# A change to a kernel

A Trainium2 kernel in Tile for eight cores. Each change is traced through the code before it is run; then its result is given, and at the end why.

## The inputs

From the reference program:

~~~python
D_MODEL = 1024
BATCH = 1
SEQ = 256
DEPTH = 2
CTX_LEN = 256
GRID_W = 64
EPS = 1e-6
N_HEADS = 8
HEAD_DIM = 64
V_DIM = 2 * HEAD_DIM
Q_WIDTH = N_HEADS * 2 * HEAD_DIM
K_WIDTH = N_HEADS * 2 * HEAD_DIM
V_WIDTH = N_HEADS * V_DIM
ATTN_WIDTH = V_WIDTH
Q_BLOCK = 128
ROPE_THETA = 10000.0
AXIS_DIM = HEAD_DIM // 2
ROPE_PAIRS = AXIS_DIM // 2
POOL_WINDOWS = (2, 4, 8, 16)
POOL_GROUPS = len(POOL_WINDOWS)
POOL_WIDTH = 512
POOL_GROUP_DIM = POOL_WIDTH // POOL_GROUPS
N_BRANCHES = 2
OFF_POOL = 0
OFF_Q = OFF_POOL + POOL_WIDTH
OFF_K = OFF_Q + Q_WIDTH
OFF_V = OFF_K + K_WIDTH
OFF_G = OFF_V + V_WIDTH
IN_WIDTH = OFF_G + N_BRANCHES * D_MODEL
D_FF = 2752
N_EXPERTS = 8
TOP_K = 2
D_FF_EXPERT = 1408
N_DENSE = (DEPTH + 1) // 2
N_MOE = DEPTH // 2
kernel_name = "hybrid_pool_diffattn_moe_dit"
_drawn_inputs = setup_float32
def setup_float32(seed: int = 0) -> dict:
    key = jax.random.key(0)
    ks = iter(jax.random.split(key, 32))
    def nrm(shape, scale):
        return jax.random.normal(next(ks), shape, jnp.float32) * scale
    D = D_MODEL
    return {
        "x": nrm((BATCH, SEQ, D), 1.0),
        "c": nrm((BATCH, D), 1.0),
        "ctx": nrm((BATCH, CTX_LEN, D), 1.0),
        "c_ctx": nrm((D,), 1.0),
        "w_mod": nrm((DEPTH, D, 6 * D), 0.5 * D ** -0.5),
        "b_mod": nrm((DEPTH, 6 * D), 0.02),
        "norm1_g": 1.0 + nrm((DEPTH, D), 0.02),
        "norm2_g": 1.0 + nrm((DEPTH, D), 0.02),
        "w_in": nrm((DEPTH, D, IN_WIDTH), D ** -0.5),
        "pool_w": nrm((DEPTH, POOL_GROUPS, POOL_GROUP_DIM, POOL_GROUP_DIM), POOL_GROUP_DIM ** -0.5),
        "pool_scale": 1.0 + nrm((DEPTH, POOL_WIDTH), 0.1),
        "lam_q1": nrm((DEPTH, HEAD_DIM), 0.1),
        "lam_k1": nrm((DEPTH, HEAD_DIM), 0.1),
        "lam_q2": nrm((DEPTH, HEAD_DIM), 0.1),
        "lam_k2": nrm((DEPTH, HEAD_DIM), 0.1),
        "subln_g": 1.0 + nrm((DEPTH, V_DIM), 0.02),
        "w_pool_proj": nrm((DEPTH, POOL_WIDTH, D), POOL_WIDTH ** -0.5),
        "w_attn_proj": nrm((DEPTH, ATTN_WIDTH, D), ATTN_WIDTH ** -0.5),
        "w_out": nrm((DEPTH, D, D), D ** -0.5),
        "ffn_w1": nrm((N_DENSE, D, D_FF), D ** -0.5),
        "ffn_w3": nrm((N_DENSE, D, D_FF), D ** -0.5),
        "ffn_w2": nrm((N_DENSE, D_FF, D), D_FF ** -0.5),
        "router_w": nrm((N_MOE, D, N_EXPERTS), D ** -0.5),
        "moe_w1": nrm((N_MOE, N_EXPERTS, D, D_FF_EXPERT), D ** -0.5),
        "moe_w3": nrm((N_MOE, N_EXPERTS, D, D_FF_EXPERT), D ** -0.5),
        "moe_w2": nrm((N_MOE, N_EXPERTS, D_FF_EXPERT, D), D_FF_EXPERT ** -0.5),
        "final_g": 1.0 + nrm((D,), 0.02),
    }
def setup_float32(seed=0):
    import zlib
    import numpy as np
    out = dict(_drawn_inputs(seed))
    spreads = {}
    factors = {'norm1_g': 5.57,
     'norm2_g': 3.097,
     'lam_q1': 5.113,
     'lam_k1': 5.009,
     'lam_q2': 5.644,
     'lam_k2': 5.085,
     'subln_g': 7.727,
     'final_g': 2.796}
    for name, (base, spread) in spreads.items():
        noise = np.random.default_rng([zlib.crc32(name.encode()), seed]).standard_normal(out[name].shape)
        drawn = base * np.exp(spread * noise) if base else spread * noise
        out[name] = __import__('jax').numpy.asarray(drawn.astype(out[name].dtype))
    for name, factor in factors.items():
        out[name] = (out[name] * factor).astype(out[name].dtype)
    return out
def setup_inputs():
    return {k: jnp.asarray(v).astype(jnp.bfloat16) for k, v in setup_float32(0).items()}
~~~

## The kernel

This version passes the check below. Parts that the changes do not touch are left out, as marked.

~~~python
import math
import ml_dtypes
import numpy as np
import concourse.bass as bass
import concourse.tile as tile
from concourse import mybir
AF = mybir.ActivationFunctionType
ALU = mybir.AluOpType
AX = mybir.AxisListType
BF = mybir.dt.bfloat16
F32 = mybir.dt.float32
HF = mybir.dt.float16
# ... lines 13 to 32 left out
def _tables():
    bf = ml_dtypes.bfloat16
    t = {}
    t["ident"] = np.eye(128, dtype=np.float32).astype(bf)
    t["identf"] = np.eye(128, dtype=np.float32)
# ... lines 38 to 55 left out
    t["onehot"] = oh
    bp = np.zeros((4, 256, 256), np.float32)
    for g, w in enumerate((2, 4, 8, 16)):
        for q in range(256):
            lo, hi = max(0, q - w // 2), min(256, q + w // 2)
            bp[g, lo:hi, q] = 1.0 / (hi - lo)
# ... lines 62 to 68 left out
PR = {'Qatt00': 3,
# ... lines 70 to 90 left out
 'cols': 1,
# ... lines 92 to 96 left out
 'hC': -2,
 'hL': -1,
# ... lines 99 to 106 left out
 'mod0b': 1.3,
 'mod1': 1.3,
 'moe': 1.5,
 'nlam': 0.5,
 'own0': -1.5,
 'own1': -2,
# ... lines 113 to 139 left out
GO = ['Learly', 'Lwout0', 'Lpool1', 'Lwap0', 'Lffn', 'Lmisc0', 'Lg0', 'Lm3a', 'Lmod0', 'Lwout1', 'Lpool0', 'Lwin1g', 'Lwap1', 'Lmod1', 'Lm1b',
 'Lwin1k', 'Lm1a', 'Lmisc1', 'Lm2', 'Lm3b']
class _Plan:
    XLAT = 2.6
    def __init__(self, issue):
        self.eng = {"pe": 0.0, "dve": 0.0, "act": 0.0, "pool": 0.0}
# ... lines 146 to 154 left out
    def op(self, e, c, inst, reads=(), writes=()):
        st = self.eng[e]
# ... lines 157 to 169 left out
        self.eng[e] = end
# ... lines 171 to 181 left out
    def exchange(self, us, dst, src):
        st = max(self.whole.get(src.tensor.name, self.cur) + 0.1, self.eng["pool"])
        self.eng["pool"] = st + 0.1
# ... lines 185 to 200 left out
    def free(self, *ps):
        self.banks += [(self.cur, p) for p in ps]
# ... lines 203 to 245 left out
    def fill(self, until):
        gap = until - self.eng["pe"]
        n = min(12, int(0.3 * gap / 0.27)) if gap > 1.5 else 0
        for _ in range(n if n >= 2 else 0):
            self.cur, self.cure = self.eng["pe"], "pe"
            self.warm()
    def run(self):
        while self.tasks:
            best = None
            for k in self.tasks:
# ... lines 256 to 258 left out
                now = self.eng["pe"]
# ... lines 260 to 281 left out
class _Eng:
    def __init__(self, plan, eng, name):
        self._p, self._e, self._n = plan, eng, name
    def __getattr__(self, nm):
        f = getattr(self._e, nm)
        def g(*a, **k):
# ... lines 288 to 311 left out
            else:
                half = nm in ("tensor_scalar", "tensor_copy") and all(k[q].dtype in (BF, HF) for q in ("out", "in0", "in_") if q in k)
# ... lines 314 to 321 left out
def kernel(tc, ins, outs):
# ... lines 323 to 326 left out
    with ExitStack() as st:
        W = st.enter_context(tc.sbuf_pool(name="wts", bufs=1))
        A = st.enter_context(tc.sbuf_pool(name="act", bufs=2))
        PS = st.enter_context(tc.psum_pool(name="ps", bufs=1))
        def load(dst, src, after=None, eng=None):
            d = (eng or nc.sync).dma_start(out=dst, in_=src)
            if after is not None:
                tc.add_manual_dep(d.ins, after.ins.name, mybir.DependencyInfo(mybir.DependencyClass.Sync, mybir.DependencyReason.DATA), reason="load order")
            return d
        P = _Plan(load)
        P.order = lambda a, b: tc.add_manual_dep(a.ins, b.ins.name, mybir.DependencyInfo(mybir.DependencyClass.NoSync, mybir.DependencyReason.DATA), reason="plan order")
        TE, DV, AC, GP = (_Eng(P, e, n) for e, n in ((nc.tensor, "pe"), (nc.vector, "dve"), (nc.scalar, "act"), (nc.gpsimd, "pool")))
        P.banks = [(0.0, PS.tile([128, 512], F32, name=f"bank{i}")) for i in range(7)]
        wbank = PS.tile([128, 512], F32, name="wbank")
        P.xs = [(0.0, W.tile([128, 8, 256], HF, name=f"xbuf{i}")) for i in range(6)]
        big = [W.tile([128, 8, 256], HF, name=f"big{i}") for i in range(2)]
        cnt = [0]
        def uid(b):
            cnt[0] += 1
            return f"{b}{cnt[0]}"
        def ps1():
            return P.banks.pop(0)[1]
        wtile = lambda shape, dt, name: W.tile(shape, dt, name=uid(name))
        identf = W.tile([128, 128], F32, name="identf")
        load(identf[:], tabs["identf"][:, :])
        rowa = W.tile([2, 128], BF, name="rowa")
        load(rowa[0:1, :], ins["c_ctx"].rearrange("(o p) -> o p", o=1), eng=nc.scalar)
# ... lines 354 to 368 stand in the diff
        win = [W.tile([128, 8, 704], BF, name=f"win{l}", tag=f"win{l}") for l in range(2)]
        def win_chunks(l, nms, split=2):
            o_ = []
            for nm in nms:
                o, c, w = COLS[nm]
                n = 8 // split
                for i in range(split):
                    o_.append([(win[l][:, i * n : i * n + n, o : o + w], ins["w_in"][l][i * n * 128 : (i + 1) * n * 128, bass.ds(pid * w + c, w)].rearrange("(k p) c -> p k c", p=128))])
            return o_
        ident = W.tile([128, 128], BF, name="ident")
        identh = W.tile([128, 128], HF, name="identh")
        identr = W.tile([128, 128], FR, name="identr")
        perm = W.tile([128, 128], BF, name="perm")
        permr = W.tile([128, 128], FR, name="permr")
        ropec = W.tile([128, 256], F32, name="ropec")
        ropes = W.tile([128, 256], F32, name="ropes")
        bpool = W.tile([128, 2, 256], BF, name="bpool")
        onehot = W.tile([128, 8], F32, name="onehot")
        xown_t = W.tile([128, 4, 128], BF, name="xown_t")
        lamr = W.tile([1, 4, 2, 64], BF, name="lamr")
        for ch in win_chunks(0, "k", 2):
            load(*ch[0])
        onesf = W.tile([128, 128], F32, name="onesf")
        DV.memset(onesf[:], 1.0)
        onesb = W.tile([128, 128], BF, name="onesb")
        DV.memset(onesb[:], 1.0)
        wsrc = W.tile([128, 512], BF, name="wsrc")
        DV.memset(wsrc[:], 0.0)
        mhalf = W.tile([128, 4], F32, name="mhalf")
        DV.memset(mhalf[:], -0.5)
        half = W.tile([128, 1], F32, name="half")
        DV.memset(half[:], 0.5)
        warm = W.tile([1, 1], F32, name="warm")
        AC.activation(out=warm[:], in_=mhalf[0:1, 0:1], func=AF.Exp)
        P.warm = lambda: TE.matmul(wbank[:], lhsT=wsrc[:, 0:128], rhs=wsrc[:], start=True, stop=True)
        P.cur, P.cure, P.dma_free = 3.4, "", 7.6
# ... lines 405 to 411 stand in the diff
        def proj_loads(l, part):
            if part == 0:
                poolw[l] = W.tile([128, 4, 128], BF, name=f"poolw{l}", tag="poolw")
                wpp[l] = W.tile([128, 4, 128], BF, name=f"wpp{l}", tag="wpp")
                psc[l] = W.tile([4, 128], BF, name=f"psc{l}")
                return [
                    [(poolw[l][:], ins["pool_w"][l].rearrange("g c d -> c g d")), (psc[l][:], ins["pool_scale"][l].rearrange("(g p) -> g p", p=128))],
                    [(wpp[l][:], col("w_pool_proj", l))],
                ]
            lst, nm = ((wap, "w_attn_proj"), (wout, "w_out"))[part - 1]
            t = W.tile([128, 8, 128], BF, name=f"{nm}{l}", tag=nm)
            lst[l] = t
            return [[(t[:, i * 4 : i * 4 + 4], col(nm, l)[:, i * 4 : i * 4 + 4])] for i in range(2)]
        w13 = W.tile([128, 2, 8, 344], BF, name="w13", tag="w13")
        w2 = W.tile([128, 3, 1024], BF, name="w2")
        blk = W.tile([128, 128], F32, name="blk")
        rw = W.tile([128, 8], BF, name="rw")
        iota = W.tile([128, 256], F32, name="iota")
        tri = W.tile([128, 128], BF, name="tri")
        fg = W.tile([128, 256], BF, name="fg")
        def misc0():
            o_ = [[(xown_t[:, 2 * s : 2 * s + 2, :], ins[nm][0][:, bass.ds(pid * 128, 128)].rearrange("(t p) c -> p t c", p=128)) for s, nm in enumerate(("ctx", "x"))]]
            return o_
        def ffn_loads():
            o_ = []
            for i, nm in enumerate(("ffn_w1", "ffn_w3")):
                src = ins[nm][0].rearrange("(k p) c -> p k c", p=128)
                o_ += [[(w13[:, i, 2 * h : 2 * h + 2], src[:, 2 * h : 2 * h + 2])] for h in range(4)]
            o_ += [[(w2[:, k, :], ins["ffn_w2"][0, k * 128 : k * 128 + 128, :])] for k in range(2)]
            o_.append([(w2[0:88, 2, :], ins["ffn_w2"][0, 256:344, :])])
            return o_
        def wmod_loads(l, c0, c1):
            if l == 1:
                wmod[1] = W.tile([128, 6144], BF, name="wmod1", tag="m2")
            return [[(wmod[l][:, c : c + 1024], ins["w_mod"][l][:, c : c + 1024])] for c in range(c0, c1, 1024)]
        def misc1():
            return [[(rw[:], ins["router_w"][0][bass.ds(pid * 128, 128), :]), (blk[:], tabs["blk"][:, :]), (iota[:], tabs["iota"][:, :]), (tri[:], tabs["tri"][:, :])]
                    + [(fg[k4 * 32 : k4 * 32 + 32], ins["final_g"].rearrange("(k c) -> k c", k=4)[k4 : k4 + 1, :].to_broadcast([32, 256])) for k4 in range(4)]]
        MW = (768, 640)
        m1, m3, m2 = [0, 0], [0, 0], [0]
        def moe_up(which, h):
            lst, nm, tags = ((m1, "moe_w1", ("wmod", "win1")), (m3, "moe_w3", ("win0", "w13")))[which]
            t = W.tile([128, 8, MW[h]], BF, name=uid("mw"), tag=tags[h])
            lst[h] = t
            src = ins[nm][0, 0].rearrange("(k p) c -> p k c", p=128)[:, :, h * 768 : h * 768 + MW[h]]
            return [[(t[:, kk : kk + 1, :], src[:, kk : kk + 1, :])] for kk in range(8)]
        def moe_down():
            t = W.tile([128, 11, 1024], BF, name="m2", tag="m2")
            m2[0] = t
            src = ins["moe_w2"][0, 0].rearrange("(k p) c -> p k c", p=128)
            return [[(t[:, a : a + 1, :], src[:, a : a + 1, :])] for a in range(0, 11)]
        def early_loads():
# ... lines 464 to 466 left out
            o_[2] += [(lamr[:, i], ins[nm][:, :].unsqueeze(0)) for i, nm in enumerate(("lam_q1", "lam_k1", "lam_q2", "lam_k2"))]
            o_.append([(onehot[:], tabs["onehot"][bass.ds(pid, 1)].rearrange("o p c -> (o p) c")), (bpool[:], tabs["bpool"][bass.ds(pid2, 1)].rearrange("o (t p) c -> p (o t) c", p=128))])
            return o_
        P.groups = [
            ("Learly", (), early_loads),
            ("Lg0", (), lambda: win_chunks(0, ("gp", "ga"))),
            ("Lmisc0", (), misc0),
# ... lines 474 to 478 left out
            ("Lmod1", ("hC", "hL"), lambda: wmod_loads(1, 0, 6144)),
# ... lines 480 to 486 left out
            ("Lm1a", ("mod0b",), lambda: moe_up(0, 0)),
            ("Lm3b", ("ffn0", "ffn1", "bias0"), lambda: moe_up(1, 1)),
            ("Lm2", ("mod1",), moe_down),
            ("Lm1b", ("z1all",), lambda: moe_up(0, 1)),
        ]
        P.groups.sort(key=lambda g: GO.index(g[0]) if g[0] in GO else 99)
        names = ("C", "L")
        def rsqrt(dst, src, mul, w):
            t = A.tile([128, 4], F32, name="rsq", tag="rsq", bufs=6)
            DV.tensor_scalar(out=t[:, 0:w], in0=src, scalar1=mul, scalar2=EPS, op0=ALU.mult, op1=ALU.add)
            GP.tensor_tensor(out=dst, in0=t[:, 0:w], in1=mhalf[:, 0:w], op=ALU.pow)
        def exch(dst, src, stream, us, **kw):
            with tc.collective(replica_groups=GROUPS, shared_outs=[dst], sems=1, stream=stream) as cc:
                (recv,) = cc.sems
                inc = cc.remote_dma_broadcast_einops(dst, src, remote_sem=recv, **kw)
                cc.wait_inc(recv, inc, acquire=[dst])
            P.exchange(us, dst, src)
        def gather(dst, src, stream, us=1.46):
            exch(dst, src, stream, us, repeat="R p f -> S p R f")
        def a2a(dst, src, stream, us=1.46):
            exch(dst, src, stream, us, rearrange="R p S f -> S p R f")
        def mm8(p, w, c0, cw, h):
            for k in range(8):
                TE.matmul(p, lhsT=w[:, k, c0 : c0 + cw], rhs=h[:, k, :], start=(k == 0), stop=(k == 7))
        pc = ps1()
        TE.matmul(pc[:, 0:2], lhsT=rowa[:], rhs=ident[0:2, 0:2], start=True, stop=True)
        ccol = wtile([128, 2], F32, "ccol")
        DV.tensor_copy(out=ccol[:], in_=pc[:, 0:2])
        P.free(pc)
        th = wtile([128, 2], F32, "th")
        AC.activation(out=th[:], in_=ccol[:], func=AF.Tanh, scale=0.5)
        sl = wtile([128, 2], F32, "sl")
        DV.scalar_tensor_tensor(out=sl[:], in0=th[:], scalar=1.0, in1=ccol[:], op0=ALU.add, op1=ALU.mult)
        DV.tensor_scalar(out=sl[:], in0=sl[:], scalar1=0.5, scalar2=None, op0=ALU.mult)
        sc = W.tile([128, 4], BF, name="sc")
        DV.tensor_copy(out=sc[:, 0:2], in_=sl[:])
# ... lines 523 to 529 stand in the diff
            mine = W.tile([128, n, 4], F32, name=f"modmine{l}{c0}")
            for a in range(0, n, 16):
                (p,) = yield 1
                for j in range(a, a + 16):
                    c = c0 + j
                    TE.matmul(p[:, 4 * (j - a) : 4 * (j - a) + 4], lhsT=wmod[l][:, c * 128 : c * 128 + 128], rhs=sc[:], start=True, stop=True)
                yield
                DV.tensor_copy(out=mine[:, a : a + 16], in_=p[:, 0:64].rearrange("p (j s) -> p j s", s=4))
                P.free(p)
                DV.tensor_tensor(out=ms[:, a : a + 16], in0=mine[:, a : a + 16, 0:2], in1=mine[:, a : a + 16, 2:4], op=ALU.add)
            x = yield "x4"
            al = x[:].rearrange("p r f -> p (r f)").bitcast(F32)[:, 0 : 16 * n].rearrange("p (r f) -> p r f", r=8)
            gather(al, ms[:].rearrange("p j s -> p (j s)"), f"mod{l}", 0.4)
            if c0 + l == 0:
                P.urgent("Learly")
            yield ("cols",)
            DV.reduce_sum(out=modt[l][:, c0:c1], in_=al.rearrange("p r (j s) -> p j s r", s=2), axis=AX.X)
            P.freex(x)
            bm = bcol[:, 48 * l + c0 : 48 * l + c1]
            DV.tensor_tensor(out=modt[l][:, c0:c1], in0=modt[l][:, c0:c1], in1=bm.unsqueeze(2).to_broadcast([128, n, 2]), op=ALU.add)
        def modpart(l, part, s):
            return modt[l][:, part * 8 : part * 8 + 8, s]
        xt = lambda i: early[:, i, :]
        rdg = [[None, None] for _ in range(4)]
        gs1 = [W.tile([128, 8], F32, name=f"gs1{s}") for s in range(2)]
        ss = W.tile([128, 4], F32, name="ss0")
        rs0 = W.tile([128, 4], F32, name="rs0")
        def stats0(s):
            for i in (2 * s, 2 * s + 1):
                junk = early[:, 8 + i % 2, :]
                if i % 2 == 0:
                    AC.activation(out=junk, in_=xt(i), func=AF.Square, accum_out=ss[:, i : i + 1])
                else:
                    DV.scalar_tensor_tensor(out=junk, in0=xt(i), scalar=1.0, in1=xt(i), op0=ALU.mult, op1=ALU.mult, accum_out=ss[:, i : i + 1])
            yield
# ... lines 565 to 584 stand in the diff
                DV.scalar_tensor_tensor(out=gs1[s][:], in0=modpart(0, 1, s), scalar=1.0, in1=cols[:, 0:8], op0=ALU.add, op1=ALU.mult)
            yield
        hT = big
        def htask(s):
            def evac(k2, p, t):
                for kk in range(2):
                    k = 2 * k2 + kk
                    sh = modpart(0, 0, s)[:, k : k + 1]
                    P.fork(t)
                    src = p[:, kk * 256 : kk * 256 + 256]
                    if (k2 + s) % 2 == 0:
                        AC.activation(out=hT[s][:, k, :], in_=src, func=AF.Identity, scale=gs1[s][:, k : k + 1], bias=sh)
                    else:
                        DV.tensor_scalar(out=hT[s][:, k, :], in0=src, scalar1=gs1[s][:, k : k + 1], scalar2=sh, op0=ALU.mult, op1=ALU.add)
                    r = P.join()
                P.free(p)
                return r
            todo = []
            for k2 in range(4):
                (p,) = yield 1
                for kk in range(2):
                    k = 2 * k2 + kk
                    for i in range(2):
                        for h in range(2):
                            c = kk * 256 + i * 128
                            TE.matmul(p[:, c : c + 128], lhsT=xt(2 * s + i)[:, k * 128 : k * 128 + 128], rhs=rdg[2 * s + i][h][:], start=(h == 0), stop=(h == 1))
                todo.append((k2, p, P.cur))
                if k2 == 1:
                    yield ("gs1",)
                if k2 >= 1:
                    evac(*todo.pop(0))
            yield
            P.cur = evac(*todo.pop(0))
        nlam = W.tile([128, 2], F32, name="nlam")
        subc = W.tile([128, 2], F32, name="subc")
        lam0 = [0.8 - 0.6 * math.exp(-0.3 * l) for l in range(2)]
        def lam_task():
            lp = A.tile([1, 2, 2, 64], F32, name="lp", bufs=1)
            lv = lamr[:].rearrange("o (a b) l d -> o a b l d", b=2)
            DV.tensor_tensor(out=lp[:], in0=lv[:, :, 0], in1=lv[:, :, 1], op=ALU.mult)
            ls = wtile([1, 2, 2], F32, "ls")
            DV.reduce_sum(out=ls[:], in_=lp[:], axis=AX.X)
            le = wtile([1, 2, 2], F32, "le")
            AC.activation(out=le[:], in_=ls[:], func=AF.Exp)
            yield
            nl = wtile([1, 2], F32, "nl")
            DV.tensor_tensor(out=nl[:], in0=le[:, 1], in1=le[:, 0], op=ALU.subtract)
            for l in range(2):
                DV.tensor_scalar(out=nl[:, l : l + 1], in0=nl[:, l : l + 1], scalar1=-lam0[l], scalar2=None, op0=ALU.add)
            (p,) = yield 1
            TE.matmul(p[:, 0:2], lhsT=onesf[0:1, :], rhs=nl[:], start=True, stop=True)
            yield
# ... lines 637 to 643 stand in the diff
            for g in range(4):
                TE.matmul(p[:, g * 128 : g * 128 + 128], lhsT=poolw[l][:, g, :], rhs=ident[:], start=True, stop=True)
            yield
            pw = A.tile([128, 4, 128], BF, name="pw", tag="pw", bufs=1)
            AC.copy(out=pw[:], in_=p[:].rearrange("p (g c) -> p g c", g=4))
            P.free(p)
            (p,) = yield 1
            TE.matmul(p[:, 0:4], lhsT=psc[l][:], rhs=ident[0:4, 0:4], start=True, stop=True)
            yield
            scol = wtile([128, 4], F32, "scol")
            DV.tensor_copy(out=scol[:], in_=p[:, 0:4])
            P.free(p)
            pwT = A.tile([128, 4, 128], HF, name="pwT", tag="pwT", bufs=1)
            for g in range(4):
                DV.tensor_scalar(out=pwT[:, g, :], in0=pw[:, g, :], scalar1=scol[:, g : g + 1], scalar2=None, op0=ALU.mult)
            wc[l] = W.tile([64, 8, 128], HF, name=f"wc{l}", tag="wc")
            for hh in range(2):
                (p2,) = yield 1
                for r in range(4):
                    rr = hh * 4 + r
                    TE.matmul(p2[0:64, r * 128 : r * 128 + 128], lhsT=pwT[:, rr // 2, (rr % 2) * 64 : (rr % 2) * 64 + 64], rhs=wpp[l][:, rr // 2, :], start=True, stop=True)
                yield
                AC.copy(out=wc[l][:, hh * 4 : hh * 4 + 4, :], in_=p2[0:64, :].rearrange("p (r c) -> p r c", r=4))
                P.free(p2)
        def shf16(l, part):
# ... lines 669 to 671 left out
        def bias_cols(res, sh, tiles, ss_=(0, 1)):
            sh = sh()
            n, w_ = len(tiles), len(ss_)
            t = W.tile([128, n, w_], F32, name=uid("bias"))
            th_ = W.tile([128, n, w_], F32, name=uid("biash"))
            DV.memset(t[:], 0.0)
            for a in range(0, n, 4):
                (p,) = yield 1
                grp = tiles[a : a + 4]
                for j, (w, c0, cw) in enumerate(grp):
                    for k in range(8):
                        TE.matmul(p[0:cw, w_ * j : w_ * j + w_], lhsT=w[:, k, c0 : c0 + cw], rhs=sh[:, k, ss_[0] : ss_[-1] + 1], start=(k == 0), stop=(k == 7))
                yield
                if all(cw == 128 for _, _, cw in grp):
                    DV.tensor_copy(out=t[:, a : a + len(grp)], in_=p[:, 0 : w_ * len(grp)].rearrange("p (j s) -> p j s", s=w_))
                else:
                    for j, (w, c0, cw) in enumerate(grp):
                        DV.tensor_copy(out=t[0:cw, a + j], in_=p[0:cw, w_ * j : w_ * j + w_])
# ... lines 690 to 756 left out
        def gates(l, s, h, rb=None, bz=None):
            for i, nm in enumerate(("gp", "ga")):
# ... lines 759 to 761 left out
                t = A.tile([128, 256], HF, name="thg", tag="thg", bufs=2)
# ... lines 763 to 774 left out
        def att(l, s, qt, qT, ks):
# ... lines 776 to 785 left out
            for m in range(2):
                DV.reduce_max(out=nm[:, m : m + 1], in_=pq[m][:, 0 : nk * 128], axis=AX.X, negate=True)
                e = A.tile([128, nk * 128], HF, name="e", tag=f"e{m}{tg}", bufs=1)
# ... lines 789 to 791 left out
            yield ("nlam",)
# ... lines 793 to 795 left out
            DV.scalar_tensor_tensor(out=rt[:], in0=rc[:, 1:2], scalar=sm[:, 0:1], in1=nlam[:, l : l + 1], op0=ALU.mult, op1=ALU.mult)
            dg = A.tile([128, 128], HF, name="dg", tag="dg" + tg, bufs=1)
            DV.tensor_scalar(out=dg[:], in0=ident[:], scalar1=rt[:], scalar2=None, op0=ALU.mult)
            (pa,) = yield 1
            for kt in range(nk):
                TE.matmul(pa[:, kt * 128 : kt * 128 + 128], lhsT=pp[0][:, kt * 128 : kt * 128 + 128], rhs=ident[:], start=True, stop=False)
                TE.matmul(pa[:, kt * 128 : kt * 128 + 128], lhsT=pp[1][:, kt * 128 : kt * 128 + 128], rhs=dg[:], start=False, stop=True)
            yield
            aT = A.tile([128, nk * 128], HF, name="aT", tag="aT" + tg, bufs=1)
# ... lines 805 to 824 left out
            on = A.tile([128, 128], HF, name="on", tag="on" + tg, bufs=1)
            DV.tensor_scalar(out=on[:], in0=po[:, 0:128], scalar1=f[:], scalar2=None, op0=ALU.mult)
            P.free(po)
            (pt,) = yield 1
            TE.matmul(pt[:, 0:128], lhsT=on[:], rhs=identh[:], start=True, stop=True)
            yield
            DV.tensor_scalar(out=aown[l, s][:, qt * 128 : qt * 128 + 128], in0=pt[:, 0:128], scalar1=subc[:, l : l + 1], scalar2=None, op0=ALU.mult)
            P.free(pt)
        PG = {}
        def merge_pool(l, s):
            x = Z["m", l, s]
            (p,) = yield 1
            for r in range(8):
                TE.matmul(p[:, 0:256], lhsT=wc[l][:, r, :], rhs=x[0:64, r, :], start=(r == 0), stop=(r == 7))
            P.freex(x)
            yield
            t1 = W.tile([128, 256], F32, name=uid("pg"), tag=f"pg{s}")
            DV.tensor_tensor(out=t1[:], in0=p[:, 0:256], in1=Gt[l, s, 0][:], op=ALU.mult)
            P.free(p)
            PG[l, s] = t1
        own = {}
        def own_task(l):
            t = wtile([128, 6, 8, 2], F32, "ownt")
            o = wtile([128, 6, 2], F32, "own")
            oh = onehot[:].unsqueeze(1).unsqueeze(3).to_broadcast([128, 6, 8, 2])
            DV.tensor_tensor(out=t[:], in0=modt[l][:].rearrange("p (a k) s -> p a k s", k=8), in1=oh, op=ALU.mult)
# ... lines 851 to 857 stand in the diff
                DV.tensor_scalar(out=gs[:, i], in0=o[:, part, :], scalar1=1.0, scalar2=on[:, c : c + 1], op0=ALU.add, op1=ALU.mult)
            own[l] = (o, gs)
            yield
        xown = [W.tile([128, 256], F32, name=f"xown{s}", tag=f"xown{s}") for s in range(2)]
        def xown_task():
            for s in range(2):
                (p,) = yield 1
                for t in range(2):
                    TE.matmul(p[:, t * 128 : t * 128 + 128], lhsT=xown_t[:, 2 * s + t, :], rhs=ident[:], start=True, stop=True)
                yield
                DV.tensor_copy(out=xown[s][:], in_=p[:, 0:256])
                P.free(p)
        XM = {}
        def merge(l, s, xo):
            x = yield "x4"
            gather(x[:], aown[l, s][:], names[s])
            yield (f"Lwap{l}", f"pg{l}{s}", f"g{l}{s}1")
            (p,) = yield 1
            mm8(p[:, 0:256], wap[l], 0, 128, x)
            P.freex(x)
            P.quiet(PR.get(f"Qma{l}{s}", 2.0))
            yield
            t2 = A.tile([128, 256], F32, name="mt2", tag="mt2")
            DV.tensor_tensor(out=t2[:], in0=p[:, 0:256], in1=Gt[l, s, 1][:], op=ALU.mult)
            P.free(p)
# ... lines 883 to 897 left out
        def spread(key, xo, gso, stream, extra=None):
# ... lines 899 to 906 left out
            sq = A.tile([128, 256], BF, name="sq", tag="sq")
# ... lines 908 to 917 left out
            P.free(p)
            sall = W.tile([128, 8, w], F32, name=uid("sall"))
            gather(sall[:], stt[:], "s" + stream, 0.1)
            yield
            tot = wtile([128, w], F32, "tot")
            DV.reduce_sum(out=tot[:], in_=sall[:].rearrange("p r f -> p f r"), axis=AX.X)
            rs = W.tile([128, 2], F32, name=uid("rsx"))
            rsqrt(rs[:], tot[:, 0:2], 1.0 / 1024, 2)
            yield
            dgs = []
            for tt in range(2):
                dg = A.tile([128, 128], F32, name="dgx", tag=f"dgs{tt}")
                DV.tensor_scalar(out=dg[:], in0=identf[:], scalar1=rs[:, tt : tt + 1], scalar2=None, op0=ALU.mult)
                dgs.append(dg)
            (pb,) = yield 1
            for tt in range(2):
                TE.matmul(pb[:, tt * 128 : tt * 128 + 128], lhsT=onesf[:], rhs=dgs[tt][:], start=True, stop=True)
            yield
            rb = W.tile([128, 256], F32, name=uid("rb"), tag="rb" + stream)
            AC.copy(out=rb[:], in_=pb[:, 0:256])
            P.free(pb)
            SP[key] += [rb, rs, tot]
        def glu(us, key, tiles, bias, ubuf, rbe):
            h = SP[key][0]
            def first(j, pa, pb, cw, t0):
# ... lines 943 to 957 stand in the diff
                return u1, u3, w_, j, cw, r
            def second(u1, u3, w_, j, cw, t0):
                bt, bh = bias(j)
                P.fork(t0)
                g_ = A.tile([128, 256], HF, name="gg", tag="gg", bufs=2)
                DV.scalar_tensor_tensor(out=g_[0:cw, :], in0=u1[0:cw, :], scalar=bt[0][0:cw], in1=w_[0:cw, :], op0=ALU.add, op1=ALU.mult)
                u = ubuf[:, j]
                DV.scalar_tensor_tensor(out=u[0:cw, :], in0=u3[0:cw, :], scalar=bt[1][0:cw], in1=g_[0:cw, :], op0=ALU.add, op1=ALU.mult)
                us.append(u)
                return P.join()
            todo, todo2 = [], []
            for j, (wa, wb, c0, cw, need) in enumerate(tiles):
                yield need
                pa, pb = yield 2
                mm8(pa[0:cw, 0:256], wa(), c0, cw, h)
                mm8(pb[0:cw, 0:256], wb(), c0, cw, h)
                if todo:
                    todo2.append(first(*todo.pop(0)))
                    if len(todo2) > 1:
                        second(*todo2.pop(0))
                todo.append((j, pa, pb, cw, P.cur))
                if j == 0:
                    yield rbe
            P.freex(h)
            yield
# ... lines 983 to 991 left out
        def ffn(s):
            us = []
            tl = [(lambda: w13[:, 0], lambda: w13[:, 1], c0, cw, ("Lffn",)) for c0, cw in ((0, 128), (128, 128), (256, 88))]
            yield from glu(us, f"f{s}", tl, lambda j: bcols(bias0, j, s), A.tile([128, 3, 256], HF, name="uf", tag=f"uf{s}", bufs=1), (f"sp0{s}", "bias0"))
# ... lines 996 to 1020 left out
            for r in range(8):
                TE.matmul(p[:, 0:256], lhsT=ident[:], rhs=x[:, r, :], start=(r == 0), stop=(r == 7))
# ... lines 1023 to 1031 left out
        def vb_task():
            wl = win[1]
            (p,) = yield 1
            for s in range(2):
                for k in range(8):
                    TE.matmul(p[:, s * 128 : s * 128 + 128], lhsT=shn[0][:, k, s : s + 1].to_broadcast([128, 128]), rhs=wl[:, k, 256:384], start=(k == 0), stop=(k == 7))
# ... lines 1038 to 1053 left out
        def kC1():
# ... lines 1055 to 1061 left out
            kC = W.tile([128, 256], FR, name="kC1", tag="k0")
# ... lines 1063 to 1083 left out
            key = names[s] + "1"
            yield from zv(1, s, SP[key][0], s == 1, SP[key][2], vb[:, s])
        def gates1():
            yield from gates(1, 1, SP["L1"][0], SP["L1"][1], bz[1])
        def perm_task():
            DV.tensor_copy(out=identr[:], in_=identf[:])
            DV.tensor_copy(out=permr[:], in_=perm[:])
            yield
        def seq(*gs):
            for g in gs:
                yield from g
        def after(names_, mk, n=None):
            if names_:
                yield tuple(names_)
            yield from mk()
        def T(name, prio, deps, mk):
            P.add(after(deps, mk), PR.get(name, prio), name)
        def shf(lst, l, part):
            def f():
                lst.append(shf16(l, part))
                return lst[0]
            return f
        for l, s in ((0, 0), (0, 1), (1, 1)):
            aown[l, s] = W.tile([128, 256], HF, name=f"aown{l}{s}")
        T("mod0a", 0, ("Swm",), lambda: mod(0, 0, 16))
# ... lines 1109 to 1114 stand in the diff
        T("perm", 1, ("gs1", "Learly"), perm_task)
        for s in (0, 1):
            S_ = names[s]
            T(f"k0{s}", 0, ("h" + S_, "Sk0") + (("perm",) if s else ()), lambda s=s: zqk0(("k", 0, s), hT[s], "k", s == 1, 1.0))
        T("q01", 0, ("hL", "perm"), lambda: zqk0(("q", 0, 1), hT[1], "q", True, 0.125))
# ... lines 1120 to 1126 stand in the diff
            ks = [("k", 0, j) for j in range(s + 1)]
            for qt in range(2):
# ... lines 1129 to 1135 stand in the diff
        for s in (1, 0):
            pr = 0 if s else 1
            T(f"mg{s}", pr, (f"at0{s}0", f"at0{s}1"), lambda s=s: merge(0, s, xown[s]))
            T(f"sp0{s}", pr, (f"mg{s}",), lambda s=s: spread(f"f{s}", XM[0, s], own[0][1][:, 1, s : s + 1], names[s]))
# ... lines 1140 to 1146 stand in the diff
        T("wc1", 2.5, ("Lpool1", "pg00", "pg01"), lambda: pool_weights(1))
        for s in (1, 0):
            T(f"sp{names[s]}1", 1 - s, (f"x1{s}", "own1"), lambda s=s: spread(names[s] + "1", X1[s], own[1][1][:, 0, s : s + 1], names[s]))
        T("kC1", 1, ("xC1", "Lwin1k", "mg0", "mg1"), kC1)
        T("zC1", 1, ("spC1", "vb", "Lwin1k", "mg0", "mg1"), lambda: zv1(0))
        T("rcl", 0, ("spL1",), rcl_task)
        T("kL1", 0, ("xL1", "Lwin1k"), lambda: qkL1(1, 128, 1.0, "k"))
        T("qL1", 0, ("xL1", "Lwin1k"), lambda: qkL1(0, 0, 0.125, "q"))
        T("zL1", 0.5, ("spL1", "vb", "Lwin1k"), lambda: zv1(1))
        T("gates1_", 2, ("spL1", "Lwin1g", "bz"), gates1)
        for qt in range(2):
            T(f"at11{qt}", 0, ("qL1", "kL1", "kC1"), lambda qt=qt: att(1, 1, qt, ("q", 1, 1), [("k", 1, 0), ("k", 1, 1)]))
        T("pg11", 1.5, ("wc1", "zL1", "g110"), lambda: merge_pool(1, 1))
        T("mgL1", 0, ("at110", "at111"), lambda: merge(1, 1, X1[1]))
        def z1free():
            P.freex(SP["C1"][0])
            P.freex(SP["L1"][0])
            return
            yield
        T("z1all", 0, ("kC1", "zC1", "kL1", "qL1", "zL1", "gates1_", "vb", "bz"), z1free)
        moe_tiles = [(0, i * 128, 128) for i in range(6)] + [(1, i * 128, 128) for i in range(5)]
        rwx = W.tile([128, 2, 8], F32, name="rwx")
        def rw_task():
            DV.tensor_scalar(out=rwx[:, 0], in0=rw[:], scalar1=own[1][1][:, 1, 1:2], scalar2=None, op0=ALU.mult)
            DV.tensor_scalar(out=rwx[:, 1], in0=rw[:], scalar1=own[1][0][:, 3, 1:2], scalar2=None, op0=ALU.mult)
            yield
        T("rwx", 2, ("own1", "Lmisc1"), rw_task)
        R = {}
# ... lines 1175 to 1180 left out
        def spread_m():
            nonlocal sm16, sg16, ysel, hsel
            sm16 = W.tile([128, 2, 256], HF, name="slots", tag="poolw")
# ... lines 1184 to 1189 left out
            sq = A.tile([128, 256], BF, name="sq", tag="sq")
# ... lines 1191 to 1229 left out
            DV.tensor_tensor(out=ot[:], in0=lg[:], in1=onehot[:].unsqueeze(1).to_broadcast([128, 2, 8]), op=ALU.mult)
            lo = W.tile([128, 2], F32, name="lo")
            DV.reduce_sum(out=lo[:], in_=ot[:], axis=AX.X)
            sel = W.tile([128, 2], F32, name="sel")
            selb = W.tile([128, 2], BF, name="selb")
            DV.tensor_tensor(out=selb[:], in0=lo[:], in1=mx[:, :, 1], op=ALU.is_ge)
            DV.tensor_tensor(out=sel[:], in0=lo[:], in1=mx[:, :, 1], op=ALU.is_ge)
# ... lines 1237 to 1247 left out
            R.update(lo=lo, mx=mx, sel=sel, pos=pos, srs=srs)
        def route2():
            lo, mx, sel, pos, srs = (R[k] for k in ("lo", "mx", "sel", "pos", "srs"))
# ... lines 1251 to 1256 left out
            DV.tensor_tensor(out=d2[:, 0], in0=mx[:, :, 1], in1=mx[:, :, 0], op=ALU.subtract)
            DV.tensor_tensor(out=d2[:, 1], in0=lo[:], in1=mx[:, :, 0], op=ALU.subtract)
# ... lines 1259 to 1282 left out
        def expert(q, ub):
# ... lines 1284 to 1304 left out
            def act(j, p, t0):
                P.fork(t0)
                t = A.tile([128, 128], HF, name="gt", tag="gt", bufs=2)
                AC.activation(out=t[:], in_=p[:, 0:128], func=AF.Tanh, scale=0.5)
                g_ = A.tile([128, 128], HF, name="gg", tag="gg", bufs=2)
# ... lines 1310 to 1339 left out
        def moe():
# ... lines 1341 to 1344 left out
            clocks, cur = dict(P.eng), P.cur
# ... lines 1346 to 1356 left out
            P.eng, P.cur = clocks, cur + 0.5
# ... lines 1358 to 1391 left out
            for g in range(2):
                (p,) = yield 1
                TE.matmul(p[:, 0:128], lhsT=res2[:, g].rearrange("p k t -> p (k t)"), rhs=identh[:], start=True, stop=False)
                for k in range(8):
                    TE.matmul(p[:, 0:128], lhsT=rc_[g][:, k, :], rhs=ident[:], start=False, stop=(k == 7))
# ... lines 1397 to 1404 left out
            of = W.tile([128, 256], BF, name="of")
            for g in range(2):
                DV.scalar_tensor_tensor(out=of[:, g * 128 : g * 128 + 128], in0=pf[g][:, 0:128], scalar=fr[:], in1=fg[:, g * 128 : g * 128 + 128], op0=ALU.mult, op1=ALU.mult)
            oall = P.xs.pop(0)[1][:].bitcast(BF)
# ... lines 1409 to 1414 left out
~~~

## The check

Each version is built for the chip and then run in the instruction-level simulator with its race detector on. The run must end, and the outputs must be finite and agree with the reference within bounds. A version can fail by a data race, a semaphore race, a deadlock, NaN or inf, wrong values, a read of memory that it has not written, or a refusal by the build. The simulator fills memory that was never written with NaN and refuses most reads of bytes that still belong to an earlier tile. Tile gives a tile its slot at its first write; tiles of one tag take their slots in the order in which the code first writes them, while other ready work may be reordered; a deadlock over slots is found when the kernel is built.

## Change 1, to the kernel above

~~~diff
--- before.py
+++ after.py
@@ -354,15 +354,16 @@
         load(rowa[1:2, :], ins["c"][:, :], eng=nc.scalar)
         wmod = [W.tile([128, 6144], BF, name="wmod0", tag="wmod"), None]
         load(wmod[0][:, 0:2048], ins["w_mod"][0][:, 0:2048])
+        rows = W.tile([16, 128], BF, name="rows")
+        load(rows[:], ins["norm1_g"].rearrange("l (k p) -> (l k) p", p=128))
+        rowb = W.tile([96, 128], BF, name="rowb")
+        load(rowb[:], ins["b_mod"].rearrange("l (k p) -> (l k) p", p=128))
         early = W.tile([128, 11, 1024], BF, name="early", tag="m2")
         for s, nm in enumerate(("ctx", "x")):
             load(early[:, 2 * s : 2 * s + 2, :], ins[nm][0].rearrange("(t p) d -> p t d", p=128))
-        rows = W.tile([34, 128], BF, name="rows")
-        load(rows[0:16, :], ins["norm1_g"].rearrange("l (k p) -> (l k) p", p=128), eng=nc.gpsimd)
-        load(rows[16:32, :], ins["norm2_g"].rearrange("l (k p) -> (l k) p", p=128), eng=nc.gpsimd)
-        load(rows[32:34, :], ins["subln_g"][:, :], eng=nc.gpsimd)
-        rowb = W.tile([96, 128], BF, name="rowb")
-        load(rowb[:], ins["b_mod"].rearrange("l (k p) -> (l k) p", p=128), eng=nc.gpsimd)
+        rows2 = W.tile([18, 128], BF, name="rows2")
+        load(rows2[0:16, :], ins["norm2_g"].rearrange("l (k p) -> (l k) p", p=128), eng=nc.gpsimd)
+        load(rows2[16:18, :], ins["subln_g"][:, :], eng=nc.gpsimd)
         pid = nc.sync.partition_id()
         pid2 = nc.sync.snap(pid // 2)
         COLS = {"q": (0, 512, 128), "k": (128, 1536, 128), "v": (256, 2560, 128), "u": (384, 0, 64), "gp": (448, 3584, 128), "ga": (576, 4608, 128)}
@@ -405,7 +406,7 @@
         P.fill(3.4)
         DV.tensor_copy(out=ident[:], in_=identf[:])
         DV.tensor_copy(out=identh[:], in_=identf[:])
-        for nm_, t_ in (("xC", 5.9), ("xL", 7.5), ("wm", 5.0), ("rows", 6.0), ("k0", 9.2)):
+        for nm_, t_ in (("xC", 6.1), ("xL", 7.7), ("wm", 5.0), ("rows", 6.0), ("rows2", 9.0), ("k0", 9.4)):
             P.ev["S" + nm_] = t_
         col = lambda nm, l: ins[nm][l].rearrange("(k p) c -> p k c", p=128)
         wap, wout, wpp, poolw, psc = [0, 0], [0, 0], [0, 0], [0, 0], [0, 0]
@@ -523,7 +524,8 @@
         DV.tensor_tensor(out=sc[:, 2:4], in0=sl[:], in1=sc[:, 0:2], op=ALU.subtract)
         modt = [W.tile([128, 48, 2], F32, name=f"modt{l}") for l in range(2)]
         bcol = W.tile([128, 96], F32, name="bcol")
-        cols = W.tile([128, 34], F32, name="cols")
+        cols = W.tile([128, 16], F32, name="cols")
+        cols2 = W.tile([128, 18], F32, name="cols2")
         def mod(l, c0, c1):
             n = c1 - c0
             ms = W.tile([128, n, 2], F32, name=f"modsum{l}{c0}")
@@ -565,20 +567,24 @@
             rsqrt(rs0[:, 2 * s : 2 * s + 2], ss[:, 2 * s : 2 * s + 2], 1.0 / 1024, 2)
             yield
             for i in (2 * s, 2 * s + 1):
-                d32 = A.tile([128, 128], F32, name="d32", tag="dgx")
-                DV.tensor_scalar(out=d32[:], in0=identf[:], scalar1=rs0[:, i : i + 1], scalar2=None, op0=ALU.mult)
                 hi = W.tile([128, 128], HF, name=f"rdh{i}")
-                DV.tensor_copy(out=hi[:], in_=d32[:])
+                DV.tensor_scalar(out=hi[:], in0=identf[:], scalar1=rs0[:, i : i + 1], scalar2=None, op0=ALU.mult)
                 lo = W.tile([128, 128], HF, name=f"rdl{i}")
-                DV.tensor_tensor(out=lo[:], in0=d32[:], in1=hi[:], op=ALU.subtract)
+                DV.scalar_tensor_tensor(out=lo[:], in0=identf[:], scalar=rs0[:, i : i + 1], in1=hi[:], op0=ALU.mult, op1=ALU.subtract)
                 rdg[i] = [hi, lo]
         def small_cols():
             (p,) = yield 1
-            TE.matmul(p[:, 0:34], lhsT=rows[:], rhs=ident[0:34, 0:34], start=True, stop=True)
+            TE.matmul(p[:, 0:16], lhsT=rows[:], rhs=ident[0:16, 0:16], start=True, stop=True)
             TE.matmul(p[:, 64:160], lhsT=rowb[:], rhs=ident[0:96, 0:96], start=True, stop=True)
             yield
-            DV.tensor_copy(out=cols[:], in_=p[:, 0:34])
+            DV.tensor_copy(out=cols[:, 0:16], in_=p[:, 0:16])
             DV.tensor_copy(out=bcol[:], in_=p[:, 64:160])
+            P.free(p)
+        def small_cols2():
+            (p,) = yield 1
+            TE.matmul(p[:, 0:18], lhsT=rows2[:], rhs=ident[0:18, 0:18], start=True, stop=True)
+            yield
+            DV.tensor_copy(out=cols2[:], in_=p[:, 0:18])
             P.free(p)
         def gs1_task():
             for s in range(2):
@@ -637,7 +643,7 @@
             DV.tensor_copy(out=nlam[:], in_=p[:, 0:2])
             P.free(p)
             for l in range(2):
-                DV.tensor_scalar(out=subc[:, l : l + 1], in0=cols[:, 32 + l : 33 + l], scalar1=1.0 - lam0[l], scalar2=None, op0=ALU.mult)
+                DV.tensor_scalar(out=subc[:, l : l + 1], in0=cols2[:, 16 + l : 17 + l], scalar1=1.0 - lam0[l], scalar2=None, op0=ALU.mult)
         wc = [0, 0]
         def pool_weights(l):
             (p,) = yield 1
@@ -851,7 +857,8 @@
             DV.reduce_sum(out=o[:], in_=t[:].rearrange("p a k s -> p a s k"), axis=AX.X)
             tn = wtile([128, 4, 8], F32, "ownn")
             on = wtile([128, 4], F32, "ownn")
-            DV.tensor_tensor(out=tn[:], in0=cols[:, 0:32].rearrange("p (a k) -> p a k", k=8), in1=onehot[:].unsqueeze(1).to_broadcast([128, 4, 8]), op=ALU.mult)
+            for q_, c_ in ((0, cols), (2, cols2)):
+                DV.tensor_tensor(out=tn[:, q_ : q_ + 2], in0=c_[:, 0:16].rearrange("p (a k) -> p a k", k=8), in1=onehot[:].unsqueeze(1).to_broadcast([128, 2, 8]), op=ALU.mult)
             DV.reduce_sum(out=on[:], in_=tn[:], axis=AX.X)
             gs = wtile([128, 2, 2], F32, "owng")
             for i, part, c in ((0, 1, l), (1, 4, 2 + l)):
@@ -943,15 +950,15 @@
                 rb = SP[key][1]
                 bt, bh = bias(j)
                 P.fork(t0)
-                u1 = A.tile([128, 256], HF, name="u1r", tag="u1r", bufs=2)
+                u1 = A.tile([128, 256], HF, name="u1r", tag="u1r", bufs=4)
                 DV.tensor_tensor(out=u1[0:cw, :], in0=pa[0:cw, 0:256], in1=rb[0:cw, :], op=ALU.mult)
                 t = A.tile([128, 256], HF, name="gt", tag="gt", bufs=2)
                 AC.activation(out=t[0:cw, :], in_=u1[0:cw, :], func=AF.Tanh, scale=0.5, bias=bh[0][0:cw])
-                w_ = A.tile([128, 256], HF, name="gw", tag="gw", bufs=2)
+                w_ = A.tile([128, 256], HF, name="gw", tag="gw", bufs=4)
                 AC.activation(out=w_[0:cw, :], in_=t[0:cw, :], func=AF.Identity, scale=0.5, bias=half[0:cw])
                 r = P.join()
                 P.fork(t0)
-                u3 = A.tile([128, 256], HF, name="u3r", tag="u3r", bufs=2)
+                u3 = A.tile([128, 256], HF, name="u3r", tag="u3r", bufs=4)
                 DV.tensor_tensor(out=u3[0:cw, :], in0=pb[0:cw, 0:256], in1=rb[0:cw, :], op=ALU.mult)
                 P.free(pa, pb)
                 P.join()
@@ -1109,6 +1116,7 @@
         T("st0", 0, ("SxC",), lambda: stats0(0))
         T("st1", 0.5, ("SxL",), lambda: stats0(1))
         T("cols", 0, ("Srows",), small_cols)
+        T("cols2", 1, ("Srows2",), small_cols2)
         T("gs1", 0, ("mod0a", "cols"), gs1_task)
         T("hC", 0, ("st0",), lambda: htask(0))
         T("hL", 0, ("st1",), lambda: htask(1))
@@ -1120,7 +1128,7 @@
         T("q00", 1.5, ("hC", "Learly"), lambda: zqk0(("q", 0, 0), hT[0], "q", False, 0.125))
         T("z0", 1, ("hC", "Learly"), lambda: zv(0, 0, hT[0], True))
         T("z1", 1, ("hL", "Learly"), lambda: zv(0, 1, hT[1], True))
-        T("nlam", 1, ("cols", "Lmisc0", "hC", "hL"), lam_task)
+        T("nlam", 1, ("cols2", "Lmisc0", "hC", "hL"), lam_task)
         for s in (1, 0):
             T(f"gates{s}", 2, ("hC", "hL", "Lg0"), lambda s=s: gates(0, s, hT[s]))
         for s in (1, 0):
@@ -1129,7 +1137,7 @@
                 T(f"at0{s}{qt}", 0 + (1 - s), (f"q0{s}",) + tuple(f"k0{j}" for j in range(s + 1)), lambda s=s, qt=qt, ks=ks: att(0, s, qt, ("q", 0, s), ks))
         T("wc0", 2, ("Lpool0",), lambda: pool_weights(0))
         T("mod0b", 1.3, ("Lmod0",), lambda: mod(0, 16, 48))
-        T("own0", 0.5, ("mod0b", "cols"), lambda: own_task(0))
+        T("own0", 0.5, ("mod0b", "cols", "cols2"), lambda: own_task(0))
         T("xown", 2, ("Lmisc0",), xown_task)
         for s in (1, 0):
             T(f"pg0{s}", 1.5, ("wc0", f"z{s}", f"g0{s}0"), lambda s=s: merge_pool(0, s))
@@ -1140,7 +1148,7 @@
             T(f"x1{s}", pr, (f"xf{s}",), lambda s=s: ffn(s))
         T("bias0", 1.5, ("Lffn", "mod0b"), lambda: bias_cols(bias0, shf(sh2, 0, 3), [(w13[:, i], c0, cw) for c0, cw in ((0, 128), (128, 128), (256, 88)) for i in range(2)]))
         T("mod1", 1.3, ("Lmod1", "mod0b"), lambda: mod(1, 0, 48))
-        T("own1", 0.5, ("mod1", "cols"), lambda: own_task(1))
+        T("own1", 0.5, ("mod1", "cols", "cols2"), lambda: own_task(1))
         T("bz", 1.3, ("mod1", "Lwin1k", "Lwin1g"), lambda: bias_cols(bz, shf(shn, 1, 0), [(win[1], c, 128) for c in (0, 128, 448, 576)]))
         T("vb", 1.3, ("bz",), vb_task)
         T("bqk", 1.3, ("bz",), bqk_task)
~~~

### Trace

1. The diff, hunk by hunk.
 - Loads: `rows` shrinks to [16,128] (norm1_g) and moves to `nc.sync`, as does `rowb` [96,128]. New `rows2` [18,128] takes norm2_g and subln_g by `nc.gpsimd`.
 - Planner times: `SxC`, `SxL` and `Sk0` move, and `Srows2` at 9.0 is added.
 - `cols` shrinks to [128,16]; `cols2` [128,18] is new.
 - `stats0`: the fp32 tile `d32` (tag `dgx`) goes; `hi` and `lo` come straight from `identf` and `rs0`.
 - `small_cols`: 16 columns instead of 34; new `small_cols2` with its own bank.
 - `lam_task`: `subc` reads `cols2[:, 16 + l]`.
 - `own_task`: `tn` is written in two halves.
 - `glu`: tags `u1r`, `gw`, `u3r` go from 2 to 4 bufs.
 - Tasks: `cols2` is added; `nlam`, `own0`, `own1` get that dependency.

2. Do the row loads fill all that is read? norm1_g is (2, 1024), and `"l (k p) -> (l k) p"` with p=128 gives 2·8 = 16 rows, the whole of `rows`. b_mod is (2, 6144), so 2·48 = 96 rows, the whole of `rowb`. norm2_g gives 16 rows into `rows2[0:16]`; subln_g is (2, 128) and goes to `rows2[16:18]`. 18 partitions, all written. The start at partition 16 belongs to a DMA destination, while the matmul takes `rows2[:]` from partition 0.

3. Does moving two loads to the sync queue lose an order? The matmuls read `rows` and `rowb` as Tile tiles, and Tile puts the wait on each DMA's completion; nothing relied on the gpsimd queue. The Trainium skill's DMA page says that two DMAs through one engine are not ordered and that the completion semaphore is the ordering available. No new load reads bytes that another load writes, and no destination is shared: `rows2[0:16]` and `rows2[16:18]` are disjoint. No race from this hunk.

4. Does the new place of `early` alter the ring of tag `m2`? `early` is still created and loaded once, ahead of `wmod1` (in `wmod_loads(1, ...)`) and `m2` (in `moe_down`). `rows` and `rowb` have tags of their own. The order of first writes is early, wmod1, m2, as it was. `Lmod1` remains gated by `("hC", "hL")`, whose tasks read `xt(i)` from `early`.

5. The two transposing matmuls. `TE.matmul(p[:, 0:16], lhsT=rows[:], rhs=ident[0:16, 0:16])` has K=16, M=128, N=16, so `p[m, n] = rows[n, m]`. The second writes p[:, 64:160] with K=96, N=96. Both have `start=True` in one bank: the second clears the written-bits of the first, but the PSUM page states that only bits are cleared and data stays. Neither accumulates. The copies read exactly 0:16 and 64:160, all written. In `small_cols2`, K=18, N=18, p[:, 0:18], and the copy reads 0:18 in full. Its bank comes by `(p,) = yield 1` and returns by `P.free(p)`. `ident` is written by `DV.tensor_copy(out=ident[:], in_=identf[:])` well before these tasks are created. All operands are bf16 with fp32 PSUM output.

6. Who still reads old column numbers? `gs1_task` reads `cols[:, 0:8]`: norm1, layer 0, inside 16. `lam_task` formerly read `cols[:, 32 + l]`, subln; now `cols2[:, 16]` for l=0 and `cols2[:, 17]` for l=1, which are the subln rows. In `own_task`, trip (0, cols) writes tn[:, 0:2] from norm1 layers 0 and 1; trip (2, cols2) writes tn[:, 2:4] from `cols2[:, 0:16]`, norm2 layers 0 and 1. `rearrange("p (a k) -> p a k", k=8)` gives [128,2,8], matching the broadcast [128,2,8]. So `on[:, c]` has norm1 at c=l and norm2 at c=2+l, as the list `((0, 1, l), (1, 4, 2 + l))` wants. `tn` is fully written before `reduce_sum`. No printed read of `cols` beyond column 15 remains.

7. Is `cols2` always written before it is read in program order? A read traced before its write would be a read of memory that it has not written. The readers are `lam_task`, gated by `("cols2", "Lmisc0", "hC", "hL")`, and `own_task(0)` and `own_task(1)`, each with "cols2" in its tuple. `after` yields those names before the body starts. `cols2` itself waits on `Srows2`, which the loop sets through `P.ev["S" + nm_] = t_`. The name has an event and no dependency on any of its readers, so there is no planner cycle. `lam_task` loses its direct wait on "cols", but it no longer reads `cols`; own_task keeps both. Attention reaches `subc` after `yield ("nlam",)`. `mod` still waits on `("cols",)` for `bcol`, which `small_cols` still writes.

8. Is `lo` still right? Before: d32 = identf·rs in fp32, hi = fp16(d32), lo = fp16(d32 − hi). Now `hi` is the same product rounded to fp16 on output, and `lo` is (identf·rs0) − hi by `scalar_tensor_tensor`, op0=mult and op1=subtract, in the order (in0 op0 scalar) op1 in1. The VectorE page says compute is FP32 internally, so the product in `lo` is unrounded to fp16. With rs = 1.0003, hi is 1.0 and lo is 0.0003. Off the diagonal: 0·rs − 0 = 0. The sign is preserved, and hi+lo restores rs in the two matmuls of `htask`.

9. Are the operands of that instruction legal? in0 is fp32 [128,128], in1 fp16 [128,128], the scalar a [128,1] fp32 column; all in SBUF, all from partition 0, so the quadrant hazard of the VectorE page does not arise. The read of `hi` after its write on the same engine needs a semaphore by that page; both are Tile tiles, so Tile supplies it. `rs0` comes from GpSimd's `pow` and is tracked likewise. `hi` and `lo` keep a separate name per i, so no ring is involved.

10. Does dropping `d32` remove a needed wait? It had a ring of two under `dgx`; the only printed similar tile, in `spread`, uses tag `dgs{tt}`. With the tile gone, its slot waits go and no reader remains.

11. Could deeper rings in `glu` deadlock or expose a stale slot? Trip j=1 runs `first(0)`, j=2 runs `first(1)` then `second(0)`, so at most about two u1/w_/u3 sets are pending between `first` and `second`. Two slots sufficed; four only put off reuse. `gt` keeps two, consumed at once by the `gw` activation. For s=0 and s=1 interleaving, four slots cover more than before. Could the tag appear elsewhere with bufs=2? `expert` prints only `gt` and `gg`, unchanged; its other lines are left out.

12. Space: six more 256-column fp16 slots are 6·512 = 3072 bytes per partition, less 1024 for the `dgx` ring if nothing else uses it. `rows2` adds 256 bytes; cols and cols2 together are the old 34 columns before padding. The growth is small and the total cannot be formed from the printed lines.

13. Weighing. The riskiest new access is the read of `cols2[:, 0:16]` and `cols2[:, 16 + l]`; it is closed by `DV.tensor_copy(out=cols2[:], in_=p[:, 0:18])` together with the "cols2" dependency on all three tasks. The fp16 split is arithmetically the same. What remains is the unseen SBUF total and any unprinted use of the altered tags. The forecast is a pass.

Verdict before the run: it passes the check (chance of passing: 90 in 100).

### Result

The version passed the check.

## Why change 1 passed

A near version deadlocked:

~~~text
concourse.bass_interp.DeadlockException: Deadlock detected!
Tile u1r_1283 (needed by I-1284, InstTensorTensor from kernel.py::288) is waiting for a slot of tag 'u1r' (without tag= or offset=, a tile's tag is its name) of pool 'act' (bufs=2); all of that tag's slots are held by u1r_1227, u1r_1254.
If the tiles on a line above must be live at the same time, raise bufs= for their tag or give some of them another tag.
Core 0, ins I-1286, InstActivation from kernel.py::288 deadlocked waiting for instruction I-1284, InstTensorTensor from kernel.py::288 to complete in instruction I-1286
[cut]
~~~

From that version to this one:

~~~diff
--- before.py
+++ after.py
@@ -951,13 +951,13 @@
                 bt, bh = bias(j)
                 P.fork(t0)
-                u1 = A.tile([128, 256], HF, name="u1r", tag="u1r", bufs=2)
+                u1 = A.tile([128, 256], HF, name="u1r", tag="u1r", bufs=4)
                 DV.tensor_tensor(out=u1[0:cw, :], in0=pa[0:cw, 0:256], in1=rb[0:cw, :], op=ALU.mult)
                 t = A.tile([128, 256], HF, name="gt", tag="gt", bufs=2)
                 AC.activation(out=t[0:cw, :], in_=u1[0:cw, :], func=AF.Tanh, scale=0.5, bias=bh[0][0:cw])
-                w_ = A.tile([128, 256], HF, name="gw", tag="gw", bufs=2)
+                w_ = A.tile([128, 256], HF, name="gw", tag="gw", bufs=4)
                 AC.activation(out=w_[0:cw, :], in_=t[0:cw, :], func=AF.Identity, scale=0.5, bias=half[0:cw])
                 r = P.join()
                 P.fork(t0)
-                u3 = A.tile([128, 256], HF, name="u3r", tag="u3r", bufs=2)
+                u3 = A.tile([128, 256], HF, name="u3r", tag="u3r", bufs=4)
                 DV.tensor_tensor(out=u3[0:cw, :], in0=pb[0:cw, 0:256], in1=rb[0:cw, :], op=ALU.mult)
                 P.free(pa, pb)
~~~

The easiest break is in `glu`. `first` writes `u1`, `w_` and `u3`; their last readers stand in `second`, one trip later. At j=1, `first(0)` leaves one set live. At j=2, `first(1)` takes a second set before `second(0)` frees the first. One `glu` alone therefore needs two slots.

`ffn(0)` and `ffn(1)` share these tags, and each trip yields. If each task holds one set, the next `first` needs a third slot before its own `second` is traced.

The near version's message shows this count: `u1r_1283`, needed by the InstTensorTensor I-1284, waits while `u1r_1227` and `u1r_1254` hold both slots. That the holders belong to two tasks is likely; the message does not say so. I-1286, an activation, waits on I-1284; it is likely the Tanh that reads `u1`.

The lines that differ raise `u1r`, `gw` and `u3r` to `bufs=4`. Over the printed loops at most three sets are live, and two tasks at two sets each make four. The loop's tail is left out. The passing kernel had 2, and likely its plan's order did not interleave the tasks this way. The rule, that a tile waits until its tag has a free slot, comes from the message.

On a chip. No chip run of this version is shown, and a pass in the simulator leaves that open.

The trace in hindsight. Steps 2 to 9 close `cols2`, the `hi`/`lo` split and the new loads soundly. The ring, the riskiest place, was closed by a wrong count.

Step 11 is false of this version: "Two slots sufficed; four only put off reuse." Two did suffice in the kernel before the change, which passed. Two suffice for one `glu`; with one set held by each of two tasks, the next `first` needs a third, and the near version with two deadlocked. "at most about two u1/w_/u3 sets are pending" holds for one task only: the printed loops reach three over two tasks. The step mentions "s=0 and s=1 interleaving" but does not count it.

Step 11 also rested on the unprinted tail of `glu` and on unprinted lines of `expert`; step 12 could form no space total. The result settles both doubts for this build.

To carry over. When a change alters planner times or task order around a ring whose tiles live across a yield, add up the live tiles of all tasks that share the tag, including the one written before the next release, and compare the sum with `bufs`.
